# A change to a kernel

A Trainium2 kernel in raw Bass. Each change is traced through the code before it is run; then its result is given, and at the end why.

## The inputs

From the reference program:

~~~python
D_MODEL = 1024
BATCH = 1
SEQ = 512
DEPTH = 2
PLE_DIM = 256
EPS = 1e-6
BLOCK = 128
SB_HEADS = 8
SB_DIM = 64
SB_WIDTH = SB_HEADS * SB_DIM
HG_HEADS = 4
HG_DK = 128
HG_DV = 128
HG_QK = HG_HEADS * HG_DK
HG_V = HG_HEADS * HG_DV
HG_CHUNK = 64
AB_SPLITS = [SB_WIDTH] * 3 + [HG_QK] * 2 + [HG_V] * 2
AB_IN = sum(AB_SPLITS)
AB_OUT = SB_WIDTH + HG_V
SW_HEADS = 16
SW_KV_HEADS = 4
SW_DIM = 64
SW_GROUP = SW_HEADS // SW_KV_HEADS
WINDOW = 128
C_IN = (SW_HEADS + 2 * SW_KV_HEADS) * SW_DIM
C_OUT = SW_HEADS * SW_DIM
N_BUCKETS = 32
MAX_DISTANCE = 128
D_FF = 2816
CONV_W = 3
N_EVEN = (DEPTH + 1) // 2
N_ODD = DEPTH // 2
DEPTH_2 = 1
CHUNK = 64
Q_BLOCK = 128
DIFF_HEADS = 8
DIFF_DH = 64
DIFF_W = DIFF_HEADS * 2 * DIFF_DH
CH_HEADS = 8
CH_DH = 64
CH_W = CH_HEADS * CH_DH
CH_LEFT = 8
REL_CLIP = 128
PEER_HEADS = 8
PEER_NKEYS = 128
PEER_NEXP = PEER_NKEYS * PEER_NKEYS
PEER_DKEY = 128
PEER_TOPK = 16
PEER_BLOCK = 128
IN_COLS = sum(IN_SIZES)
_drawn_inputs = setup_inputs
def setup_inputs(seed=0):
    out = dict(first_inputs(seed))
    for name, value in second_inputs(seed + 1).items():
        if name != "x":
            out[name + "_2"] = value
    return out
def setup_inputs(seed=0):
    import zlib
    import numpy as np
    out = dict(_drawn_inputs(seed))
    spreads = {}
    factors = {'mix_norm': 3.307,
     'hg_out_norm': 5.742,
     'q_norm': 8.0,
     'k_norm': 8.0,
     'sinks': 8.0,
     'ffn_norm': 3.113,
     'ffn_conv_b': 3.078,
     'ple_norm': 8.0,
     'norm1_w_2': 6.333,
     'b_gate_2': 8.0,
     'diff_lq1_2': 8.0,
     'diff_lk1_2': 5.402,
     'diff_lq2_2': 4.599,
     'diff_lk2_2': 3.41,
     'diff_subln_w_2': 8.0,
     'chunk_rel_bias_2': 8.0,
     'norm2_w_2': 8.0,
     'peer_wq_2': 6.434,
     'peer_keys_2': 6.447,
     'peer_u_2': 7.09,
     'peer_v_2': 6.433,
     'final_norm_w_2': 2.782}
    for name, (base, spread) in spreads.items():
        noise = np.random.default_rng([zlib.crc32(name.encode()), seed]).standard_normal(out[name].shape)
        drawn = base * np.exp(spread * noise) if base else spread * noise
        out[name] = __import__('jax').numpy.asarray(drawn.astype(out[name].dtype))
    for name, factor in factors.items():
        out[name] = (out[name] * factor).astype(out[name].dtype)
    return out
~~~

## The kernel

This version passes the check below. Parts that the changes do not touch are left out, as marked.

~~~python
import math
from contextlib import ExitStack, contextmanager
import numpy as np
import concourse.bass as bass
import concourse.mybir as mybir
F32 = mybir.dt.float32
F32R = mybir.dt.float32r
U32 = mybir.dt.uint32
I32 = mybir.dt.int32
ACT = mybir.ActivationFunctionType
ALU = mybir.AluOpType
AX = mybir.AxisListType
P = 128
TOKENS = 512
BLOCKS = TOKENS // P
DENSE_BLOCKS = BLOCKS - 1
DENSE = DENSE_BLOCKS * P
D_MODEL = 1024
D_TILES = D_MODEL // P
# ... lines 20 to 36 left out
PEER_HEADS, PEER_KEYS, TOPK = 8, 128, 16
# ... lines 38 to 47 left out
    at, out = 0, {}
    for name, width in widths.items():
# ... lines 50 to 60 left out
    row, col = np.arange(P)[:, None], np.arange(P)[None, :]
# ... lines 62 to 89 left out
    def __init__(self, memory, tiles, low=None):
        self.memory, self.tiles = memory, tiles
# ... lines 92 to 102 left out
def cut(ap, start, size):
    return ap[:, bass.ds(start, size)]
# ... lines 105 to 119 left out
def split_product(k, out, left, right, start, stop):
    for n, (a, b) in enumerate(((0, 0), (1, 0), (0, 1))):
        last = k.nc.tensor.matmul(out, left[a], right[b], start=start and n == 0, stop=stop and n == 2,
                                  skip_group_check=True)
        if n == 0:
            begun = last
    return begun, last
class Core:
# ... lines 128 to 148 left out
        self.x_high, self.x_low, self.squared, self.summed, self.inverted = (
            self.sem(s) for s in ("operand_high", "operand_low", "squared", "squares_summed", "norm_inverted"))
# ... lines 151 to 157 left out
    def scope(self, at=None):
        before = self.pointer
        if at is not None:
            self.pointer = at
        yield
        self.pointer = before
    def take(self, columns, dtype=F32):
        self.named += 1
        at = self.arena + self.pointer
        self.pointer += (4 * columns + 31) // 32 * 32
        return self.nc.alloc_sbuf_tensor_at(f"memory_{self.named}", [P, columns], dtype, offset=at)[:, :]
# ... lines 169 to 171 left out
        before = self.counts.get(name, 0)
        self.counts[name] = before + count
        return before
    def sem(self, name):
        if self.period is None:
            return self.ctx.enter_context(self.nc.semaphore(name))
        self.period_sems.append(self.period.enter_context(self.nc.semaphore(name)))
        return self.period_sems[-1]
    def lasting(self, name):
        if name not in self.kept:
            self.kept[name] = self.ctx.enter_context(self.nc.semaphore(name))
        return self.kept[name]
# ... lines 184 to 187 left out
        stages, before = [], []
# ... lines 189 to 196 left out
        for period, _ in before:
# ... lines 198 to 208 left out
    def const(self, name):
        at, width = CONST_AT[name]
        return self.consts[:, at:at + width]
    def column(self, name, index=None):
        at, width = COLUMN_AT[name]
# ... lines 214 to 217 left out
        at = place * 2 * SLOT + n * P
# ... lines 219 to 242 left out
        self.memory = k.banks[:, index, :]
        self.before = k.users.get(index)
# ... lines 245 to 259 left out
        self.memory, self.before, self.free = k.banks[:, index, :], k.users.get(index), free
# ... lines 261 to 265 left out
    def __init__(self, k, memory, tiles, low=None):
        super().__init__(memory, tiles, low)
        self.k = k
        self.made_before = k.reserve("operand", tiles)
# ... lines 270 to 277 left out
    for kk in range(ktiles):
        if awaited:
            operand.await_tile(pe, kk)
        begun, last = split_product(k, bank.memory, weight(k, pe, first + kk), operand(kk), kk == 0, kk == ktiles - 1)
# ... lines 282 to 286 left out
    for n, kk in tiles:
        at = first + n * D_TILES + kk
# ... lines 289 to 292 left out
        begun, last = split_product(k, banks[n].memory, weight(k, pe, at), operand(kk), kk == 0, kk == D_TILES - 1)
# ... lines 294 to 298 left out
    def __init__(self, k, gain, memory, common, by_token=False):
        self.k, self.gain, self.memory, self.by_token = k, gain, memory, by_token
# ... lines 301 to 314 left out
        k.nc.scalar.activation(self.out.high(n), h, ACT.Copy, scale=k.column(self.gain, n)).then_inc(k.x_high, 1)
# ... lines 316 to 334 left out
        k.nc.tensor.matmul(self.sum_bank.memory, k.const("ones"), self.total, start=True,
                           stop=True).then_inc(k.filled, 1)
# ... lines 337 to 345 left out
        k.nc.scalar.activation(self.deviation, self.sum_bank.memory, ACT.Sqrt, bias=k.const("eps"),
                               scale=1.0 / D_MODEL).then_inc(k.freed["scalar"], 1)
# ... lines 348 to 361 left out
        self.work = [k.take(512) for _ in range(4)]
        self.rstd = k.take(512)
        self.embedding = k.take(PLE_TILES * 512)
        with k.scope(at=SMALL_AT):
# ... lines 366 to 374 left out
    with k.scope(at=B_AT):
# ... lines 376 to 405 left out
def normed_heads(k, normed, tiles, evacuate, parts, width, value_of, meet=False):
# ... lines 407 to 565 left out
    before = layer * D_TILES
# ... lines 567 to 630 left out
        with k.scope(at=X_AT + 16 * KB):
# ... lines 632 to 635 left out
        self.bank = Bank(self.k, "vector")
# ... lines 637 to 677 left out
    GROUPS = ((0, 512), (512, 512), (1024, 256))
# ... lines 679 to 682 left out
    def units(count, dtype=F32):
        return [k.take(512, dtype) for _ in range(count)]
    with k.scope(at=X_AT):
        values_b, values_a = units(BLOCKS), units(BLOCKS)
        part, softplus, behind_0, behind_1, odd_queries = (k.take(n) for n in (1280, 1280, 256, 128, 512))
    with k.scope(at=B_AT):
        queries_a, keys_a, queries_b, keep, decay, forget = (units(4) for _ in range(6))
        k_turned, to_end, from_start, states = units(4)
    gathered, gated, squares, silu_gate = k_turned, to_end, from_start, decay
    difference, scores = forget[0:2], forget[2:4]
    q_part, k_part = common.work[0:2], common.work[2:4]
    with k.scope(at=B_AT):
        stick_high, head_low, head_high, stick_low = (units(4, F32R) for _ in range(4))
    masks, weights = common.embedding, part
    with k.scope(at=SMALL_AT + 64):
# ... lines 698 to 711 left out
    (scored, absolute, exp_neg, log1p, summed, exponents, weighted, applied, half_high, half_low) = (
        k.sem("stick_" + s) for s in ("scored", "absolute", "exp_neg", "log1p", "softplus", "exponents", "weights",
                                      "applied", "half_high", "half_low"))
# ... lines 715 to 731 left out
    for t, count in enumerate(counts):
# ... lines 733 to 754 left out
        for kind, i, level in cross_uses(t):
# ... lines 756 to 769 left out
        at = BAND_AT[j]
# ... lines 771 to 781 left out
        mm = k.nc.tensor.matmul
# ... lines 783 to 847 left out
                    last = k.nc.tensor.transpose(bank[:, t], to_end[:, t], k.const("ident"))
# ... lines 849 to 877 left out
                last = k.nc.tensor.transpose(out_bank.memory[:, t], gathered[:, t], k.const("ident"))
# ... lines 879 to 938 left out
        for kk in range(D_TILES):
# ... lines 940 to 956 left out
        work = products()
# ... lines 958 to 980 left out
        for _ in work:
# ... lines 982 to 1009 left out
                v_.tensor_tensor_scan(decay[n][:, t], k.const("ones"), forget[n][:, t], 0.0, ALU.mult,
                                      ALU.add).then_inc(scanned, 1)
# ... lines 1012 to 1122 left out
        for n, buffer in enumerate(q_part + k_part):
# ... lines 1124 to 1139 left out
        for buffer in scores:
# ... lines 1141 to 1302 left out
        self.memory, self.at = k.take(count), 0
# ... lines 1304 to 1306 left out
def window_layer(k, common, normed, after_norm):
    STEPS, LAST, PAIRS, BAND = 32, 35, SW_HEADS // 2, 2 * P + 1
    with k.scope(at=X_AT):
# ... lines 1310 to 1312 left out
        turned = [k.take(512) for _ in range(3)]
    with k.scope(at=0):
        probs = [k.take(2 * BAND) for _ in range(3)]
    with k.scope(at=B_AT):
# ... lines 1317 to 1319 left out
    with k.scope(at=B_AT):
# ... lines 1321 to 1323 left out
    with k.scope(at=SMALL_AT + 64):
# ... lines 1325 to 1327 left out
     turned_up, copied, attended, squared, rooted, inverted) = (
# ... lines 1329 to 1353 left out
    score_banks = [Held(k, 2 + f, (biased, 2 * STEPS - 1 + f)) for f in range(2)]
# ... lines 1355 to 1373 left out
        mm = k.nc.tensor.matmul
# ... lines 1375 to 1425 left out
                    last = k.nc.tensor.transpose(cut(bank, f * 256 + at, P), cut(buffer(t, f), at, P), k.const("ident"))
# ... lines 1427 to 1484 left out
        work = products()
# ... lines 1486 to 1500 left out
        for _ in work:
# ... lines 1502 to 1680 left out
def branches(k, common, normed, after_norm):
    DIFF_STEPS, STEPS, LAST = 32, 48, 53
    with k.scope(at=X_AT):
# ... lines 1684 to 1689 left out
        gathered = [k.take(512) for _ in range(2)]
        third_turned = k.take(512)
    with k.scope(at=X_AT):
# ... lines 1693 to 1697 left out
    with k.scope(at=gate_at):
        merged_high = k.take(8 * 512, F32R)
    with k.scope(at=low_at):
        merged = Operand(k, merged_high, 8, k.take(8 * 512, F32R))
    with k.scope(at=SMALL_AT + 64):
        columns = Columns(k, 67)
    even, odd = common.work[0:3], [common.work[3], odd_buffer]
    turned = [cut(common.embedding, n * 512, 512) for n in range(2)] + [third_turned]
    bias = [cut(table, 1024 + n * 512, 512) for n in range(2)]
    shift, total, inverse, ratio, squares_sum, spread, factor, minus = (
        columns(n) for n in (4, 16, 8, 2, 8, 8, 8, 5))
# ... lines 1709 to 1746 left out
    score_banks = [Held(k, 2 + f, (biased, 2 * STEPS - 1 + f)) for f in range(2)]
# ... lines 1748 to 1751 left out
    last = [(Bank(k, "vector"), Bank(k, None, (gated_c, n + 1)), Bank(k, None, (k.x_low, merged.made_before + n + 1)))
            for n in range(D_TILES)]
# ... lines 1754 to 1880 left out
    def vector(dve):
# ... lines 1882 to 1905 left out
        def biased_scores(t, f):
# ... lines 1907 to 1911 left out
            v.tensor_tensor_reduce(out=buffer(t, f), in0=score_banks[f].memory[:, 0:(t % 4 + 1) * P], in1=bias_of(t, f),
                                   scale=1.0, scalar=3e38, op0=ALU.add, op1=ALU.min,
                                   accum_out=shift_of(t, f)).then_inc(biased, 1)
# ... lines 1915 to 1924 left out
        def evacuate_dense(n):
            out, scale = dense_place(n)
# ... lines 1927 to 1929 left out
        def size(group):
# ... lines 1931 to 2012 left out
    def scalar(act):
        a = k.nc.scalar
        def make_bias(head):
            if head >= 2:
                act.wait_ge(biased, 8 * (head - 1))
            a.activation(bias[head % 2], k.const("distance"), ACT.Copy,
                         scale=cut(k.const("slopes"), head, 1)).then_inc(bias_made, 1)
# ... lines 2020 to 2027 left out
        def exponent(t, f):
            act.wait_ge(biased, 2 * t + f + 1)
            a.activation(buffer(t, f), buffer(t, f), ACT.Exp, bias=shift_of(t, f), scale=-1.0,
                         accum_out=total_of(t, f)).then_inc(exped, 1)
# ... lines 2032 to 2045 left out
        def high(group):
            operand, n = (out_d, group) if group < 8 else (out_c, group - 8)
            act.wait_ge(turned_up, turn_uses[group] + 1)
            a.activation(operand.high(n), turn_banks[turn_uses[group] % 2].memory, ACT.Copy,
                         scale=k.column("subln", 0) if group < 8 else 1.0).then_inc(k.x_high, 1)
# ... lines 2051 to 2095 left out
def expert_layer(k, common, normed):
    SLOTS, UNITS = PEER_KEYS // 2, 2 * PEER_KEYS
# ... lines 2098 to 2119 stand in the diff
        hn = Operand(k, k.take(2 * D_TILES * TOKENS, F32R), D_TILES)
    key_table = common.embedding
    with k.scope(at=X_AT):
        scores = [k.take(lists * P), k.take(lists * P)]
        sums = [k.take(PEER_HEADS * TOPK * TOPK) for _ in range(2)]
# ... lines 2125 to 2131 stand in the diff
        row_col, row_col_f, chosen = k.take(2 * P), k.take(2 * P), k.take(3 * P)
        match = k.take(PEER_HEADS * TOPK * TOPK)
# ... lines 2134 to 2136 left out
    with k.scope(at=scratch_at):
        hots = [k.take(2 * BATCH * P) for _ in range(DEPTH)]
        expert_f, expert, share_of, hid, applied = (k.take(P) for _ in range(5))
        result_sums, deviation, rstd, spare = k.take(2 * BLOCKS), k.take(2 * BLOCKS), k.take(BLOCKS), k.take(8)
        gathered = [k.take(D_MODEL) for _ in range(2)]
# ... lines 2142 to 2151 left out
    with k.scope(at=B_AT):
        of_block = [k.take(D_MODEL) for _ in range(BLOCKS)]
    with k.scope(at=HN_AT):
        parts = [k.take(D_MODEL) for _ in range(2 * BLOCKS)]
    with k.scope(at=HN_AT):
        gain_row, results, last_result = k.take(D_MODEL), [k.take(D_MODEL) for _ in range(2)], k.take(D_MODEL)
    with k.scope(at=HN_AT + 16 * KB):
# ... lines 2159 to 2181 stand in the diff
        return cut(operand, n * DENSE, DENSE)
# ... lines 2183 to 2191 stand in the diff
            homes.append(LATE[(i - TAIL_FREE) % len(LATE)])
    uses, before = [], []
    for i, home in enumerate(homes):
        uses.append(homes[:i + 1].count(home))
        before.append(max([j for j in range(i) if homes[j] == home], default=None))
    (keys_in, normalised, scored, copied, order, exp_in, exp_out, chosen_ready, turned_up, emptied, activated, hot,
     weighted, made, matrix_copied, iota_placed, multiplied, high_made, ready, used, out_filled, gain_in, result_summed,
     result_sized, result_rooted, result_inverted, result_made, unit_begun, unit_high, residual_turned, residual_kept,
     tokens_turned, indexed, eaten, weighed, applied_made, scaled) = (k.lasting("experts_" + s) for s in (
         "keys_in", "normalised", "scored", "scores_copied", "order", "to_exp", "exped", "chosen", "turned", "emptied",
         "activated", "hot", "weighted", "made", "matrix_copied", "iota_placed", "multiplied", "high_made", "ready",
         "used", "out_filled", "gain_in", "result_summed", "result_sized", "result_rooted", "result_inverted",
         "result_made", "unit_begun", "unit_high", "residual_turned", "residual_kept", "tokens_turned", "indexed",
# ... lines 2205 to 2210 stand in the diff
    results_out = [k.lasting(f"experts_results_out_{n}") for n in range(2)]
    row_in = [k.lasting(f"experts_row_in_{n}") for n in range(len(gathered))]
# ... lines 2213 to 2219 left out
    score_banks = [Held(k, n, (matrix_copied, batches - 1 + n)) for n in range(2)]
# ... lines 2221 to 2227 left out
    tokens = k.banks[:, 6:8, :].rearrange("p b n -> p (b n)")
# ... lines 2229 to 2299 left out
    def tensor(pe):
        mm = k.nc.tensor.matmul
        def score(r, s):
# ... lines 2303 to 2317 left out
            last.then_inc(scored, 1)
        def turn_residual():
            for bank in token_banks:
                bank.await_free(pe)
            for n in range(D_TILES):
                last = mm(tokens[:, n * P:(n + 1) * P], cut(k.h, n * TOKENS + DENSE, P), k.const("ident"), start=True,
                          stop=True, skip_group_check=True)
            last.then_inc(residual_turned, 1)
        def turn_tokens():
# ... lines 2327 to 2333 stand in the diff
            bank = hidden_banks[n]
            bank.await_free(pe)
            unit_begins(pe, n)
# ... lines 2337 to 2353 stand in the diff
            last.then_inc(turned_up, 1)
        def matrix(g):
# ... lines 2356 to 2359 left out
            if g >= 2:
# ... lines 2361 to 2366 stand in the diff
                          start=True, stop=True, skip_group_check=True)
# ... lines 2368 to 2376 left out
        for n in range(PEER_KEYS):
            if n == 2:
                turn_tokens()
            for r in range(1, BLOCKS):
                if n in (SCORE_AT[r], SCORE_AT[r] + 1):
# ... lines 2382 to 2387 stand in the diff
        for b in range(DENSE_BLOCKS):
            for half in range(2):
                bank = out_banks[2 * b + half]
                bank.await_free(pe)
                for n in range(4):
                    mm(bank.memory[:, n * P:(n + 1) * P],
                       cut(k.h, (4 * half + n) * TOKENS + b * P, P), k.const("ident"), start=n == 0, stop=False,
                       skip_group_check=True)
# ... lines 2396 to 2402 left out
        for e in range(PEER_KEYS - 2):
            unit_begins(pe, PEER_KEYS + e)
            pe.wait_ge(ready, e + 1)
            for b in range(DENSE_BLOCKS):
                for half in range(2):
                    begun, last = apply(e, b, half)
# ... lines 2409 to 2414 left out
        for b in range(DENSE_BLOCKS):
            for half in range(2):
                begun, _ = apply(PEER_KEYS - 2, b, half)
                if b == 0 and half == 0:
                    release_unit(begun, UNITS - 2)
                _, last = apply(PEER_KEYS - 1, b, half)
# ... lines 2421 to 2434 stand in the diff
                v.tensor_tensor(applied, applied, share_of, ALU.mult).then_inc(applied_made, 1)
                dve.wait_ge(applied_made, 1)
            dve.wait_ge(eaten, i)
            v.scalar_tensor_tensor(out=tokens, in0=row, scalar=cut(applied, j, 1), in1=tokens if j else residual,
                                   op0=ALU.mult, op1=ALU.add).then_inc(eaten, 1)
    def vector(dve):
        v = k.nc.vector
# ... lines 2442 to 2449 stand in the diff
                dve.wait_ge(k.x_low, hn.made_before + n - 1)
            v.scalar_tensor_tensor(out=y, in0=cut(k.h, n * 512, 512), scalar=k.column(normed.gain, n), in1=common.rstd,
# ... lines 2452 to 2468 stand in the diff
                def of(memory, n, size):
                    return memory[:, n * size:(n + 1) * size]
                for n in range(count):
# ... lines 2472 to 2504 left out
            for s in range(2):
# ... lines 2506 to 2510 left out
                then(v.tensor_reduce(chosen[:, s * P:(s + 1) * P], match.rearrange("p (n c) -> p n c", c=TOPK), AX.X,
                                     ALU.add))
            if sparse_block:
# ... lines 2514 to 2523 stand in the diff
            v.tensor_tensor(share.rearrange("p (h r) -> p h r", h=PEER_HEADS), exps,
                            inverse.unsqueeze(2).broadcast_to(by_head), ALU.mult).then_inc(chosen_ready, 1)
# ... lines 2526 to 2556 left out
        def gated_low(e):
            dve.wait_ge(high_made, e + 1)
            v.tensor_tensor(operand_low(e % 4), gated[e % 2], operand_high(e % 4).bitcast(F32),
                            ALU.subtract).then_inc(ready, 1)
        def value_low(unit):
# ... lines 2562 to 2564 left out
            dve.wait_ge(unit_high, unit + 1)
            v.tensor_tensor(low, raw, high.bitcast(F32), ALU.subtract).then_inc(k.weights_ready[place], PIECES // 2)
        normed.vector_invert(dve)
        for n in range(D_TILES):
            query_banks[n].await_filled(dve)
            v.tensor_tensor(queries.rearrange("p (b h t) -> p h b t", b=BLOCKS, h=PEER_HEADS)[:, n],
                            by_block(query_banks[n].memory), by_block(common.rstd), ALU.mult).then_inc(k.freed["vector"], 1)
            normalise(n)
            if n:
# ... lines 2574 to 2581 stand in the diff
            one_hot(g)
            consume(len(share(IN_MATRIX, g, batches)))
# ... lines 2584 to 2586 left out
        for e in range(PEER_KEYS):
            gate(e)
            if e:
                gated_low(e - 1)
                if by_vector(PEER_KEYS + e - 1):
                    value_low(PEER_KEYS + e - 1)
            consume(max(0, planned(PEER_KEYS + e + 1) - sparse_done[0]))
# ... lines 2594 to 2604 stand in the diff
            dve.wait_ge(result_summed, 2 * n + 2)
            v.tensor_tensor(deviation[:, n:n + 1], result_sums[:, 2 * n:2 * n + 1], result_sums[:, 2 * n + 1:2 * n + 2],
                            ALU.add).then_inc(result_sized, 1)
# ... lines 2608 to 2622 left out
    def scalar(act):
# ... lines 2624 to 2633 left out
        def copy_scores(r, s):
            act.wait_ge(scored, 2 * r + s + 1)
            if r and s == 0:
                act.wait_ge(order, first_steps[r - 1] + 2)
            for n in range(2):
                a.activation(scores[0][:, (2 * s + n) * 512:(2 * s + n + 1) * 512], score_banks[n].memory,
                             ACT.Copy).then_inc(copied, 1)
        def keep_residual():
            act.wait_ge(residual_turned, 1)
            act.wait_ge(k.x_low, hn.made_before + D_TILES)
            for n in range(2):
                a.activation(residual[:, n * 512:(n + 1) * 512], token_banks[n].memory, ACT.Copy).then_inc(residual_kept, 1)
        def activate(n):
            bank, buffer = hidden_banks[n], buffers[n // 2 % 2]
# ... lines 2648 to 2661 stand in the diff
        def copy_matrix(g):
            portion = g // per_portion
# ... lines 2664 to 2668 left out
            a.activation(by_key[:, :, at:at + BATCH],
                         score_banks[g % 2].memory.rearrange("p (n t) -> p n t", t=BATCH),
                         ACT.Copy).then_inc(matrix_copied, 1)
# ... lines 2672 to 2675 left out
        def scale_rows(g):
            act.wait_ge(hot, g + 1)
            for t in range(BATCH):
                row = cut(hots[g % DEPTH], t * P, P)
                a.activation(row, row, ACT.Copy, scale=cut(turned, 2 * DENSE + g * BATCH + t, 1)).then_inc(scaled, 1)
        act.dma_start(key_table, k.dram["peer_keys"]).then_inc(keys_in, 16)
# ... lines 2682 to 2688 stand in the diff
        copy_scores(0, 0)
        copy_scores(0, 1)
# ... lines 2691 to 2693 left out
        for n in range(PEER_KEYS):
            for r in range(1, BLOCKS):
                if n in (SCORE_AT[r], SCORE_AT[r] + 1):
                    copy_scores(r, n - SCORE_AT[r])
                if n == TURN_AT[r]:
                    empty_choices(r)
# ... lines 2700 to 2706 stand in the diff
                    a.activation(exped_s, shifted, ACT.Exp).then_inc(exp_out, 1)
            activate(n)
# ... lines 2709 to 2715 left out
        for p in range(2):
            act.wait_ge(hidden_written[p], 16 * ((PEER_KEYS - GROUP) // 4))
        for e in range(PEER_KEYS):
            if e == 0:
                act.wait_ge(eaten, max(i for i in range(DOTS) if homes[i] in ASKED[len(ALWAYS):]) + 1)
            if e == 2:
# ... lines 2722 to 2728 stand in the diff
                act.wait_ge(used, e - 3)
            a.activation(operand_high(e % 4), gated[e % 2], ACT.Copy).then_inc(high_made, 1)
            if e == 1:
                unit_split(PEER_KEYS + 2)
            if e >= 3:
                unit_split(PEER_KEYS + e)
        a.activation(spare[:, 0:1], k.const("eps"), ACT.Sqrt)
# ... lines 2736 to 2742 stand in the diff
                             accum_out=result_sums[:, 2 * n + half:2 * n + half + 1]).then_inc(result_summed, 1)
            act.wait_ge(result_sized, n + 1)
            a.activation(deviation[:, BLOCKS + n:BLOCKS + n + 1], deviation[:, n:n + 1], ACT.Sqrt, bias=k.const("eps"),
                         scale=1.0 / D_MODEL).then_inc(result_rooted, 1)
# ... lines 2747 to 2752 left out
        a.activation(half, half, ACT.Copy, scale=rstd[:, n:n + 1]).then_inc(last_scaled, 1)
# ... lines 2754 to 2769 left out
    def pool_part(pool):
        issued = [0]
        def fetch(i):
            home = homes[i]
            if i == 0:
                pool.wait_ge(indexed, 1)
            if uses[i] == 1:
                if home == 2 or home in ASKED[len(ALWAYS):]:
                    pool.wait_ge(scored, 2 if home == 2 else 2 * (home - len(ALWAYS)) + 4)
                if home in (3, 4):
                    pool.wait_ge(tokens_turned, 1)
                if home >= AFTER_HIDDEN:
# ... lines 2782 to 2792 stand in the diff
                                      cut(high, n * PIECE, PIECE).bitcast(F32),
                                      ALU.subtract).then_inc(k.weights_ready[unit_place(unit)[0]], 1)
        for unit in range(UNITS):
            if not by_vector(unit):
                pool.wait_ge(unit_high, unit + 1)
                k.hold(pool)
# ... lines 2799 to 2814 stand in the diff
    first_steps = [0]
    for r in range(BLOCKS):
        first_steps.append(first_steps[-1] + (21 if ORDER[r] == DENSE_BLOCKS else 20))
    return [Stage(tensor, vector, scalar)]
def load_inputs(k):
    PARTS = [(0, 1), (1, 1), (2, 2), (4, 2), (6, 2)]
# ... lines 2821 to 2824 left out
    def load_part(eng, n):
        at, count = PARTS[n]
        eng.dma_start(cut(k.h, at * 512, count * 512), cut(k.dram["x"], at * 512, count * 512)).then_inc(x_in[n], 16)
# ... lines 2828 to 2844 left out
def program(nc, dram):
    ctx = ExitStack()
    with ctx:
# ... lines 2848 to 2852 left out
        with k.scope(at=HN_AT):
            hn = k.take(2 * D_TILES * TOKENS, F32R)
# ... lines 2855 to 2908 left out
        def _(pool):
            def split(place, turn, by_piece=False):
# ... lines 2911 to 2925 left out
                ahead = 0
                if by_piece:
# ... lines 2928 to 2932 left out
                    ahead = 2
# ... lines 2934 to 3034 left out
def build(nc, shapes):
    dram = {n: nc.dram_tensor(f"in_{n}", s, F32, kind="ExternalInput").ap() for n, s in shapes.items()}
    dram["out"] = nc.dram_tensor("out_0", (TOKENS, D_MODEL), F32, kind="ExternalOutput").ap()
    dram["window_rows"] = nc.dram_tensor("window_rows", (SW_HEADS, P, BUCKET_ROWS), F32).ap()
    dram["chunk_rows"] = nc.dram_tensor("chunk_rows", (CH_HEADS, P, TOKENS + P - 1), F32).ap()
    dram["hidden"] = nc.dram_tensor("hidden", (PEER_KEYS // 2, P, 2 * DENSE), F32).ap()
    dram["routing"] = nc.dram_tensor("routing", (DENSE // 32, P, PEER_KEYS, 32), F32).ap()
# ... lines 3042 to 3051 left out
~~~

## The check

Each version is built for the chip and then run in the instruction-level simulator with its race detector on. The run must end, and the outputs must be finite and agree with the reference within bounds. A version can fail by a data race, a semaphore race, a deadlock, NaN or inf, wrong values, a read of memory that it has not written, or a refusal by the build. The simulator fills memory that was never written with NaN and refuses most reads of bytes that still belong to an earlier tile. The race detector takes semaphore waits and drains, with what follows from them, as order. Queue order serves between TensorE's matmuls and transposes, except in the row-tile case below; on another engine it does not order a compute instruction's write after an earlier compute instruction's read, whatever the distance. It also counts as data races, when nothing orders them, two engines on one PSUM bank and 32-partition quadrant, reads included; two matmuls from different row tiles of one tiling mode into one bank and quadrant; and two Pool instructions in which different Q7 cores both read or both write the same 16 partitions, the cores being counted from each operand's start partition. A wait on an engine's compute instruction covers its earlier compute instructions. Most reads of SBUF or PSUM bytes last written under another tensor's name are refused, padding included.

## Change 1, to the kernel above

~~~diff
--- before.py
+++ after.py
@@ -2098,22 +2098,33 @@
     BATCH, DEPTH, PORTION, GROUP, GROUPS_KEPT = 4, 4, 32, 4, 3
     batches, per_portion, portions = DENSE // BATCH, PORTION // BATCH, DENSE // PORTION
     lists = 2 * PEER_HEADS
-    ORDER = [DENSE_BLOCKS] + list(range(DENSE_BLOCKS))
+    ORDER = [DENSE_BLOCKS, DENSE_BLOCKS - 1] + list(range(DENSE_BLOCKS - 1))
     RESULT_ORDER = [DENSE_BLOCKS] + list(range(DENSE_BLOCKS))
-    DOTS = P
-    SCORE_AT, EXP_AT, TURN_AT = [0, 8, 27, 50], [15, 38, 60, 82], [None, 45, 67, 84]
-    MATRIX_FIRST, MATRIX_COUNT = 85, 34
-    IN_ROUTE, IN_MATRIX, BEFORE_GATES = [0, 22, 22, 22], 50, 12
+    PICKED, GROUPS = 16, P // 16
+    WIDE, FIRST_PICKED = DENSE - PICKED, P - PICKED
+    DOTS = P + PICKED
+    ROWS = DOTS + P
+    SCORE_AT, EXP_AT, TURN_AT = [0, 8, 20, 46], [10, 32, 54, 77], [None, 40, 63, 83]
+    MATRIX_FIRST, MATRIX_COUNT = 84, 34
+    IN_ROUTE, IN_MATRIX, BEFORE_GATES = [0, 26, 27, 27], 52, 12
+    PICKED_AT, NUMBERS_AT, TOKENS_AT, FACTORS_AT = 50, 42, 50, 73
+    STEP_TIMES = [32, 116, 148, 193, 201, 224, 252, 315, 343, 375, 378, 382, 405, 428, 451, 474, 497, 520]
     SPARSE_END = 123
     def planned(unit):
-        marks = [(19, 0), (42, 22), (64, 44), (84, 66), (118, 116), (125, DOTS), (PEER_KEYS + 3, DOTS),
-                 (PEER_KEYS + SPARSE_END, 2 * DOTS)]
+        marks = [(10, 0), (34, 26), (57, 53), (80, 80), (117, 132), (125, DOTS), (PEER_KEYS + 3, DOTS),
+                 (PEER_KEYS + SPARSE_END, ROWS)]
         if unit <= marks[0][0]:
             return 0
         for (u0, c0), (u1, c1) in zip(marks, marks[1:]):
             if unit <= u1:
                 return c0 + (c1 - c0) * (unit - u0) // (u1 - u0)
         return marks[-1][1]
+    def job(i):
+        if i >= DOTS:
+            return "value", i - DOTS
+        if PICKED_AT <= i < PICKED_AT + PICKED:
+            return "picked", i - PICKED_AT
+        return "sparse", i if i < PICKED_AT else i - PICKED
     def share(total, n, count):
         return range(n * total // count, (n + 1) * total // count)
     with k.scope(at=HN_AT):
@@ -2125,7 +2136,9 @@
     with k.scope(at=B_AT):
         queries = k.take(D_TILES * TOKENS)
         turned = k.take(3 * DENSE)
-        buffers = [k.take(2 * DENSE) for _ in range(2)]
+        buffer_pair = k.take(4 * DENSE)
+        buffers = [cut(buffer_pair, n * 2 * DENSE, 2 * DENSE) for n in range(2)]
+        ones = buffer_pair.rearrange("p (n t) -> p n t", t=DENSE)[:, :, WIDE:DENSE]
         scratch_at = k.pointer
         best, index = (k.take(lists * TOPK) for _ in range(2))
         picked, pick, shifted, exped_s = (k.take(PEER_HEADS * TOPK) for _ in range(4))
@@ -2159,23 +2172,34 @@
         squares = [k.take(512) for _ in range(2)]
     gathered += [of_block[DENSE_BLOCKS], parts[DENSE_BLOCKS], parts[BLOCKS + DENSE_BLOCKS]]
     ALWAYS = list(range(len(gathered)))
-    gathered += of_block[0:DENSE_BLOCKS]
+    gathered += [of_block[b] for b in ORDER[1:]]
+    picked_tokens = gathered[-1]
     ASKED = ALWAYS + list(range(len(ALWAYS), len(gathered)))
     gathered += [parts[5], parts[6]]
     LATE = ALWAYS + [len(gathered) - 2, len(gathered) - 1]
     AFTER_HIDDEN = len(gathered) - 2
     gathered += [parts[0], parts[1], parts[2], parts[4]]
     APPLIED = LATE + list(range(len(gathered) - 4, len(gathered)))
-    TAIL_FREE = 2 * DOTS - 24
+    TAIL_FREE = ROWS - 24
     residual = k.nc.alloc_sbuf_tensor_at("experts_residual", [P, D_MODEL], F32, offset=k.arena)[:, :]
     gated = [cut(x, 0, DENSE) for x in common.work[2:4]]
     three, quad = [P, BATCH, P], [P, PEER_HEADS, TOPK, TOPK]
     best4 = best.rearrange("p (s h r) -> p h s r", h=PEER_HEADS, s=2)
     def by_block(x):
         return x.rearrange("p (b t) -> p b t", t=P)
-    def hn_tile(side, n):
-        half = cut(hn.memory, side * D_TILES * TOKENS, D_TILES * TOKENS)
-        return half.rearrange("p (b k t) -> p k b t", b=BLOCKS, k=D_TILES)[:, n]
+    def hn_dense(side, n, width=DENSE, at=0):
+        return cut(hn.memory, side * D_TILES * TOKENS + n * DENSE + at, width)
+    def hn_sparse(side, n):
+        return cut(hn.memory, side * D_TILES * TOKENS + D_TILES * DENSE + n * P, P)
+    def repeated(x):
+        return x.unsqueeze(1).broadcast_to([P, GROUPS, PICKED])
+    def by_group(x):
+        return x.rearrange("p (q t) -> p q t", t=PICKED)
+    numbers, picked_hid, picked_factor, group_mask, token_mask = (
+        cut(common.work[2], at, size) for at, size in ((0, PICKED), (16, PICKED), (32, PICKED), (48, GROUPS), (64, PICKED)))
+    chooser, all_numbers, spread, placed = (cut(common.work[3], n * P, P) for n in range(4))
+    with k.scope(at=0):
+        picked_sum = k.take(D_MODEL)
     def by_scalar(g):
         return g % 3 != 2
     def operand_high(n):
@@ -2183,9 +2207,10 @@
     def operand_low(n):
         return cut(operand, (4 + n) * DENSE, DENSE)
     homes = []
-    for i in range(2 * DOTS):
+    for i in range(ROWS):
         if i < DOTS:
-            homes.append(ASKED[i % (6 if i < 12 else 7 if i < 33 else 8 if i < 112 else len(ALWAYS))])
+            last_picked = PICKED_AT + PICKED
+            homes.append(ASKED[i % (6 if i < 18 else 7 if i < last_picked else 8 if i < 128 else len(ALWAYS))])
         elif i < TAIL_FREE:
             homes.append(APPLIED[(i - DOTS) % len(APPLIED)])
         else:
@@ -2205,6 +2230,10 @@
          "sparse_eaten", "weighed", "applied_made", "scaled"))
     last_weighed, last_made, last_scaled, last_half_out = (
         k.lasting("experts_last_" + s) for s in ("weighed", "made", "scaled", "half_out"))
+    (ones_placed, picked_summed, masks_made, numbered, spread_copied, numbers_made, picked_turned, picked_kept,
+     factors_made, factors_placed, factors_turned, picked_weighed) = (k.lasting("experts_" + s) for s in (
+         "ones_placed", "picked_summed", "masks_made", "numbered", "spread_copied", "numbers_made", "picked_turned",
+         "picked_kept", "factors_made", "factors_placed", "factors_turned", "picked_weighed"))
     hidden_written = [k.lasting(f"experts_hidden_written_{n}") for n in range(2)]
     stored = [k.lasting(f"experts_stored_{n}") for n in range(2)]
     group_in = [k.lasting(f"experts_group_in_{n}") for n in range(GROUPS_KEPT)]
@@ -2327,7 +2356,7 @@
             pe.wait_ge(residual_kept, 2)
             for n in range(D_TILES):
                 for side in range(2):
-                    last = mm(tokens[:, n * P:(n + 1) * P], hn_tile(side, n)[:, DENSE_BLOCKS].bitcast(F32),
+                    last = mm(tokens[:, n * P:(n + 1) * P], hn_sparse(side, n).bitcast(F32),
                               k.const("ident"), start=side == 0, stop=side == 1, skip_group_check=True)
             last.then_inc(tokens_turned, 1)
         def hidden(n):
@@ -2337,17 +2366,40 @@
             for kk in range(D_TILES):
                 if n == 0:
                     hn.await_tile(pe, kk)
-                begun, last = split_product(k, by_block(cut(bank.memory, 0, DENSE)),
+                begun, last = split_product(k, cut(bank.memory, 0, WIDE),
                                             k.tile(unit_place(n)[0], n % 2 * D_TILES + kk),
-                                            [hn_tile(side, kk)[:, 0:DENSE_BLOCKS] for side in range(2)], kk == 0, kk == D_TILES - 1)
+                                            [hn_dense(side, kk, WIDE) for side in range(2)], kk == 0, kk == D_TILES - 1)
                 if kk == 0:
                     release_unit(begun, n)
             last.then_inc(k.filled, 1)
+        def turn_picked():
+            pe.wait_ge(copied, 4 * BLOCKS)
+            pe.wait_ge(picked_summed, 1)
+            for n in range(D_TILES):
+                last = mm(score_banks[n // 4].memory[:, n % 4 * P:(n % 4 + 1) * P],
+                          cut(picked_sum, n * P, P), k.const("ident"), start=True, stop=True,
+                          skip_group_check=True)
+            last.then_inc(picked_turned, 1)
+        def spread_numbers():
+            pe.wait_ge(masks_made, 3)
+            pe.wait_ge(numbered, 1)
+            mm(score_banks[0].memory[:, 3 * P:4 * P], chooser, all_numbers, start=True,
+               stop=True, skip_group_check=True)
+        def turn_factors():
+            pe.wait_ge(factors_placed, 1)
+            mm(score_banks[1].memory[:, 0:PICKED], placed, token_mask, start=True, stop=True,
+               skip_group_check=True).then_inc(factors_turned, 1)
         def turn_choices(r):
             pe.wait_ge(copied, 4 * min(r + 2, BLOCKS))
             pe.wait_ge(chosen_ready, r + 1)
             if r >= 2:
                 pe.wait_ge(emptied, 3 * (r - 1))
+            if r == 1:
+                spread_numbers()
+            if r == 2:
+                pe.wait_ge(picked_kept, 2)
+            if r == BLOCKS - 1:
+                turn_factors()
             for n in range(3):
                 last = k.nc.tensor.transpose(score_banks[0].memory[:, n * P:(n + 1) * P], chosen[:, n * P:(n + 1) * P],
                                              k.const("ident"))
@@ -2361,6 +2413,7 @@
                 pe.wait_ge(matrix_copied, g - 1)
             else:
                 pe.wait_ge(emptied, 3 * DENSE_BLOCKS)
+                pe.wait_ge(picked_weighed, 1)
             by_key = score_banks[g % 2].memory.rearrange("p (n t) -> p t n", t=BATCH)
             for t in range(BATCH):
                 last = mm(by_key[:, t, :], cut(hots[g % DEPTH], t * P, P), cut(hots[g % DEPTH], (BATCH + t) * P, P),
@@ -2382,6 +2435,8 @@
                     score(r, n - SCORE_AT[r])
                 if n == TURN_AT[r]:
                     turn_choices(r)
+            if n == TOKENS_AT:
+                turn_picked()
             hidden(n)
             for g in matrix_after.get(n, ()):
                 matrix(g)
@@ -2421,14 +2476,17 @@
                 last.then_inc(out_filled, 1)
     def sparse(dve, i):
         v = k.nc.vector
-        j = i % DOTS
+        kind, j = job(i)
         row = gathered[homes[i]]
         dve.wait_ge(row_in[homes[i]], 16 * uses[i])
         if i == 0:
             dve.wait_ge(tokens_turned, 1)
-        if i < DOTS:
-            v.tensor_tensor_reduce(out=row, in0=row, in1=tokens, scale=1.0, scalar=0.0, op0=ALU.mult, op1=ALU.add,
-                                   accum_out=cut(hid, j, 1)).then_inc(eaten, 1)
+        if i == PICKED_AT:
+            dve.wait_ge(picked_kept, 2)
+        if kind != "value":
+            of, to = (tokens, hid) if kind == "sparse" else (picked_tokens, picked_hid)
+            v.tensor_tensor_reduce(out=row, in0=row, in1=of, scale=1.0, scalar=0.0, op0=ALU.mult, op1=ALU.add,
+                                   accum_out=cut(to, j, 1)).then_inc(eaten, 1)
         else:
             if j == 0:
                 dve.wait_ge(weighed, 1)
@@ -2442,8 +2500,42 @@
         steps_done, sparse_done = [0], [0]
         def consume(count):
             for _ in range(count):
+                if sparse_done[0] == NUMBERS_AT:
+                    take_numbers()
                 sparse(dve, sparse_done[0])
                 sparse_done[0] += 1
+        def prepare_picked():
+            dve.wait_ge(k.x_low, hn.made_before + D_TILES)
+            v.tensor_tensor(picked_sum.rearrange("p (n q t) -> p n q t", q=GROUPS, t=PICKED),
+                            *(cut(hn.memory, side * D_TILES * TOKENS, D_TILES * DENSE).rearrange(
+                                "p (n t) -> p n t", t=DENSE)[:, :, WIDE:DENSE].bitcast(F32).unsqueeze(2).broadcast_to(
+                                    [P, D_TILES, GROUPS, PICKED]) for side in range(2)),
+                            ALU.add).then_inc(picked_summed, 1)
+            ident = k.const("ident")
+            v.tensor_copy(by_group(chooser), repeated(ident[:, FIRST_PICKED:P])).then_inc(masks_made, 1)
+            v.tensor_reduce(group_mask, by_group(ident), AX.X, ALU.add).then_inc(masks_made, 1)
+            v.tensor_reduce(token_mask, ident.rearrange("p (q t) -> p t q", t=PICKED), AX.X, ALU.add).then_inc(masks_made, 1)
+        def of_group(x):
+            return x.unsqueeze(2).broadcast_to([P, GROUPS, PICKED])
+        def take_numbers():
+            dve.wait_ge(spread_copied, 1)
+            dve.wait_ge(masks_made, 3)
+            v.tensor_tensor(by_group(spread), by_group(spread), of_group(group_mask), ALU.mult).then_inc(numbers_made, 1)
+            dve.wait_ge(numbers_made, 1)
+            v.tensor_reduce(picked_hid, spread.rearrange("p (q j) -> p j q", j=PICKED), AX.X, ALU.add).then_inc(numbers_made, 1)
+            dve.wait_ge(numbers_made, 2)
+            v.tensor_copy(numbers.bitcast(U32), picked_hid).then_inc(numbers_made, 1)
+            dve.wait_ge(numbers_made, 3)
+        def place_factors():
+            dve.wait_ge(factors_made, 1)
+            v.tensor_tensor(by_group(placed), picked_factor.unsqueeze(1).broadcast_to([P, GROUPS, PICKED]),
+                            of_group(group_mask), ALU.mult).then_inc(factors_placed, 1)
+        def weigh_picked():
+            dve.wait_ge(factors_turned, 1)
+            dve.wait_ge(emptied, 6)
+            shares_picked = cut(turned, 2 * DENSE + WIDE, PICKED)
+            v.tensor_tensor(shares_picked, shares_picked, score_banks[1].memory[:, 0:PICKED],
+                            ALU.mult).then_inc(picked_weighed, 1)
         def normalise(n):
             y = common.work[n % 2]
             if n >= 2:
@@ -2452,17 +2544,21 @@
                                    op0=ALU.mult, op1=ALU.mult).then_inc(normalised, 1)
         def normalised_low(n):
             dve.wait_ge(k.x_high, hn.made_before + n + 1)
-            v.tensor_tensor(hn_tile(1, n), by_block(common.work[n % 2]), hn_tile(0, n).bitcast(F32), ALU.subtract).then_inc(k.x_low, 1)
+            y = common.work[n % 2]
+            v.tensor_tensor(hn_dense(1, n), y[:, 0:DENSE], hn_dense(0, n).bitcast(F32), ALU.subtract)
+            v.tensor_tensor(hn_sparse(1, n), y[:, DENSE:TOKENS], hn_sparse(0, n).bitcast(F32), ALU.subtract).then_inc(k.x_low, 1)
         def route(r):
-            step, left = [0], [IN_ROUTE[r]]
+            step, left, counting = [0], [IN_ROUTE[r]], [IN_ROUTE[r] > 0]
             sparse_block = ORDER[r] == DENSE_BLOCKS
             def then(instruction):
                 steps_done[0] += 1
                 step[0] += 1
                 instruction.then_inc(order, 1)
-                if left[0] > 2 and (r > 1 or step[0] > 1):
-                    consume(1)
-                    left[0] -= 1
+                if counting[0] and step[0] <= len(STEP_TIMES):
+                    goal = IN_ROUTE[r] * STEP_TIMES[step[0] - 1] // STEP_TIMES[-1]
+                    count = max(0, goal - (IN_ROUTE[r] - left[0])) if r > 1 or step[0] > 1 else 0
+                    consume(count)
+                    left[0] -= count
                 dve.wait_ge(order, steps_done[0])
                 k.hold(dve)
             def ranked(count, width, values, spare, top, where):
@@ -2514,10 +2610,13 @@
                 then(v.scalar_tensor_tensor(out=expert_f, in0=chosen[:, 0:P], scalar=float(PEER_KEYS),
                                             in1=chosen[:, P:2 * P], op0=ALU.mult, op1=ALU.add))
                 v.tensor_copy(expert.bitcast(U32), expert_f).then_inc(indexed, 1)
+            if r == 1:
+                v.scalar_tensor_tensor(out=all_numbers, in0=chosen[:, 0:P], scalar=float(PEER_KEYS), in1=chosen[:, P:2 * P],
+                                       op0=ALU.mult, op1=ALU.add).then_inc(numbered, 1)
             consume(left[0])
             dve.wait_ge(exp_out, r + 1)
             exps = exped_s.rearrange("p (h r) -> p h r", h=PEER_HEADS)
-            left[0] = 0
+            left[0], counting[0] = 0, False
             then(v.tensor_reduce(total, exps, AX.X, ALU.add))
             then(v.reciprocal(inverse, total))
             share = share_of if sparse_block else chosen[:, 2 * P:3 * P]
@@ -2574,8 +2673,13 @@
                 normalised_low(n - 1)
         normalised_low(D_TILES - 1)
         scratch_bank.await_free(dve)
+        v.memset(ones, 1.0).then_inc(ones_placed, 1)
         for r in range(BLOCKS):
             route(r)
+            if r == 0:
+                prepare_picked()
+        place_factors()
+        weigh_picked()
         dve.wait_ge(emptied, 3 * DENSE_BLOCKS)
         dve.wait_ge(iota_placed, 2)
         for g in range(batches):
@@ -2594,11 +2698,11 @@
         gated_low(PEER_KEYS - 1)
         if by_vector(UNITS - 1):
             value_low(UNITS - 1)
-        consume(2 * DOTS - sparse_done[0])
+        consume(ROWS - sparse_done[0])
         dve.wait_ge(gain_in, 16)
         for n, b in enumerate(RESULT_ORDER):
             if n == BLOCKS - 1:
-                dve.wait_ge(eaten, 2 * DOTS)
+                dve.wait_ge(eaten, ROWS)
                 dve.wait_ge(result_summed, 2 * n + 1)
                 v.tensor_tensor(last_result[:, 0:512], k.banks[:, 2 * b, :], gain_row[:, 0:512],
                                 ALU.mult).then_inc(last_weighed, 1)
@@ -2648,14 +2752,16 @@
             if n % 2 == 0 and n >= 4:
                 act.wait_ge(hidden_written[n // 2 % 2], 16 * (n // 4))
             bank.await_filled(act)
-            a.activation(buffer[:, n % 2 * DENSE:(n % 2 + 1) * DENSE], cut(bank.memory, 0, DENSE),
-                         ACT.Gelu).then_inc(activated, 1)
+            a.activation(cut(buffer, n % 2 * DENSE, WIDE), cut(bank.memory, 0, WIDE), ACT.Gelu).then_inc(activated, 1)
             if n % 2 and n < PEER_KEYS - GROUP:
                 act.wait_ge(activated, n + 1)
+                act.wait_ge(ones_placed, 1)
                 act.dma_start(k.dram["hidden"][n // 2], buffer).then_inc(hidden_written[n // 2 % 2], 16)
         def empty_choices(r):
             b = ORDER[r]
             act.wait_ge(turned_up, r)
+            if r == 1:
+                a.activation(spread, score_banks[0].memory[:, 3 * P:4 * P], ACT.Copy).then_inc(spread_copied, 1)
             for n in range(3):
                 a.activation(cut(turned, n * DENSE + b * P, P), score_banks[0].memory[:, n * P:(n + 1) * P],
                              ACT.Copy).then_inc(emptied, 1)
@@ -2682,7 +2788,9 @@
         normed.scalar_root(act)
         for n in range(D_TILES):
             act.wait_ge(normalised, n + 1)
-            a.activation(hn_tile(0, n), by_block(common.work[n % 2]), ACT.Copy).then_inc(k.x_high, 1)
+            y = common.work[n % 2]
+            a.activation(hn_dense(0, n), y[:, 0:DENSE], ACT.Copy)
+            a.activation(hn_sparse(0, n), y[:, DENSE:TOKENS], ACT.Copy).then_inc(k.x_high, 1)
             if n == 5:
                 unit_split(0)
                 unit_split(1)
@@ -2700,7 +2808,16 @@
                     if r == BLOCKS - 1:
                         a.activation(iota, k.const("iota"), ACT.Copy).then_inc(iota_placed, 1)
                         act.wait_ge(emptied, 3 * DENSE_BLOCKS)
+                        act.wait_ge(picked_weighed, 1)
                         a.activation(shares, cut(turned, 2 * DENSE, DENSE), ACT.Copy).then_inc(iota_placed, 1)
+            if n == TOKENS_AT:
+                act.wait_ge(picked_turned, 1)
+                for half in range(2):
+                    a.activation(picked_tokens[:, half * 512:(half + 1) * 512], score_banks[half].memory,
+                                 ACT.Copy).then_inc(picked_kept, 1)
+            if n == FACTORS_AT:
+                act.wait_ge(eaten, PICKED_AT + PICKED)
+                a.activation(picked_factor, picked_hid, ACT.Gelu).then_inc(factors_made, 1)
             for r in range(BLOCKS):
                 if n == EXP_AT[r]:
                     act.wait_ge(exp_in, r + 1)
@@ -2722,7 +2839,7 @@
                 act.wait_ge(eaten, DOTS)
                 a.activation(applied, hid, ACT.Gelu).then_inc(weighed, 1)
             if e == SPARSE_END:
-                act.wait_ge(eaten, max(i for i in range(2 * DOTS) if homes[i] > LATE[-1]) + 1)
+                act.wait_ge(eaten, max(i for i in range(ROWS) if homes[i] > LATE[-1]) + 1)
                 act.dma_start(gain_row, k.dram["final_row"]).then_inc(gain_in, 16)
             act.wait_ge(multiplied, e + 1)
             if e >= 4:
@@ -2736,7 +2853,7 @@
         for n, b in enumerate(RESULT_ORDER):
             for half in range(2):
                 if n == 0:
-                    act.wait_ge(eaten, 2 * DOTS)
+                    act.wait_ge(eaten, ROWS)
                 else:
                     act.wait_ge(out_filled, 2 * b + half + 1)
                 a.activation(squares[half], k.banks[:, 2 * b + half, :], ACT.Square,
@@ -2782,11 +2899,14 @@
                     hidden_banks[-1].await_filled(pool)
             if before[i] is not None:
                 pool.wait_ge(eaten, before[i] + 1)
+            kind, j = job(i)
+            if i == PICKED_AT:
+                pool.wait_ge(numbers_made, 3)
             table = k.dram["peer_u"] if i < DOTS else k.dram["peer_v"]
-            j = i % DOTS
+            of = numbers if kind == "picked" else expert
             k.nc.gpsimd.indirect_dma_start(
                 gathered[home], None, table,
-                bass.IndirectOffsetOnAxis(ap=expert[:, j:j + 1].bitcast(U32), axis=0)).then_inc(row_in[home], 16)
+                bass.IndirectOffsetOnAxis(ap=of[:, j:j + 1].bitcast(U32), axis=0)).then_inc(row_in[home], 16)
         def make_low(unit, n):
             raw, high, low = halves(unit)
             k.nc.gpsimd.tensor_tensor(cut(low, n * PIECE, PIECE), cut(raw, n * PIECE, PIECE),
@@ -2799,16 +2919,16 @@
                 for n in range(PIECES // 2):
                     make_low(unit, n)
             if unit < PEER_KEYS:
-                ahead = 4 if unit < 32 else 5 if unit < 54 else 6
-                goal = planned(unit - 3) + ahead if unit > 20 else 0
+                ahead = 4 if unit < 34 else 5 if unit < 70 else 6
+                goal = planned(unit - 3) + ahead if unit > 13 else 0
             else:
-                goal = min(2 * DOTS, planned(unit) + 8)
+                goal = min(ROWS, planned(unit) + 8)
             if unit < PEER_KEYS + 3:
                 goal = min(goal, DOTS + len(ALWAYS))
             while issued[0] < goal:
                 fetch(issued[0])
                 issued[0] += 1
-        while issued[0] < 2 * DOTS:
+        while issued[0] < ROWS:
             fetch(issued[0])
             issued[0] += 1
     k.expert_pool = pool_part
~~~

### Trace

1. Hunks in order.
- Constants: ORDER becomes [3, 2, 0, 1]; PICKED 16, GROUPS 8, WIDE 368, FIRST_PICKED 112, DOTS 144, ROWS 272; new `job(i)`.
- `buffers` become cuts of `buffer_pair`, with the strided view `ones`.
- `gathered` takes `of_block[2]`, `[0]`, `[1]`; `picked_tokens` is `of_block[1]`.
- `hn_tile` is split into dense and sparse layouts.
- Small names are cut from `common.work[2]` and `[3]`; `picked_sum = k.take(D_MODEL)` at scope 0.
- `homes` gets new moduli; twelve semaphores are added.
- Tensor: narrower hidden, `turn_picked`, `spread_numbers`, `turn_factors` on score banks 0 and 1, and a wait in `matrix`.
- Vector: picked dots, number making, factor placing, paced routing, `ones` memset.
- Scalar: narrower Gelu, spread copy, picked copy, factor Gelu, two-part high writes.
- Pool: `numbers` as offsets, new goals, ROWS.

2. Operand layout. High: `a.activation(hn_dense(0, n), y[:, 0:DENSE], ACT.Copy)`, then the sparse copy with `k.x_high`. Low: two subtracts, the second counted on `k.x_low`. For n=0, dense takes columns 0..383 and sparse 3072..3199; for n=7, 2688..3071 and 3968..4095. They tile 4096 columns without overlap. Only the second instruction increments, but by the check's rule a wait on it covers the earlier one. Step closes.

3. Does the hidden DMA carry uninitialised columns? Gelu writes columns 0..367 of each half, and `ones` covers 368..383 of all four halves. `act.wait_ge(ones_placed, 1)` precedes each `act.dma_start(k.dram["hidden"]...)`. No Gelu overwrites those columns, so the ones last into units 126 and 127.

4. Picked indices. WIDE..383 is the last 16 tokens of block 2, and ORDER[1]=2, so route(1) makes those choices. `all_numbers` is written there with `numbered`, and `spread_numbers` waits `masks_made` 3 and `numbered` 1. The matrix `chooser` repeats identity columns 112..127, so output row m is token 112 + m%16. Multiplying by `group_mask` and summing over q in `take_numbers` leaves each partition its own rank. `numbers_made` reaches 3 before fetch(50), by `if i == PICKED_AT: pool.wait_ge(numbers_made, 3)`. The chain is ordered.

5. Could home 7 (`picked_tokens`) be refilled too early? For i < 66 the modulus is at most 7, so homes are 0..6. The first use of home 7 is i=71 (71 % 8). Its `before` is None, so it has no eaten wait of its own. However i=66 has home 66 % 8 = 2, and i=65 had 65 % 7 = 2, so `pool.wait_ge(eaten, before[i] + 1)` waits for 66 before fetch(66). Pool issues 71 later. The picked dots 50..65 are thus finished; it closes on that reuse.

6. The ACT copy into `picked_tokens` overlaps `queries` bytes. `turn_picked` waits `copied` 16, so all score matmuls are done, and ACT waits `picked_turned` 1. The vector waits `picked_kept` 2 at i=50. Closed.

7. PSUM. Bank 0 columns 384..511 take the spread at r=1. ACT copies them before the `emptied` increments, and r=2's transposes wait `emptied` 3. `turn_picked` comes after `copied` 16, whose last copies ACT makes at n=47, behind `empty_choices(1)` at n=40. r=2 waits `picked_kept` 2. `turn_factors` writes bank 1, the vector waits `factors_turned`, and `matrix(0)` and `matrix(1)` follow `picked_weighed`. No collision is seen.

8. Deadlock. Job 42 falls in route(2) and needs `spread_copied`, made by ACT at n=40. ACT at n=73 waits `eaten` 66. Routes 1 and 2 consume 53, and route 3 reaches 66 before its final `exp_out` wait for n=77. Pool at unit 73 has a goal of planned(70)+6, above 66. No cycle appears.

9. Who owns the bytes of `picked_sum`? `take` uses `at = self.arena + self.pointer`, and `with k.scope(at=0)` sets the pointer to 0. So `picked_sum` is [128, 1024] F32 at `k.arena`, 4096 bytes per partition. The context line `residual = k.nc.alloc_sbuf_tensor_at("experts_residual", [P, D_MODEL], F32, offset=k.arena)` names the same 4096 bytes. Are the lifetimes disjoint?

10. `residual` is written by `keep_residual`, two halves counted on `residual_kept`. PE's `turn_tokens`, called at n=2, waits `residual_kept` 2, so both halves are written before PE can go on to hidden(2). ACT reaches its n=10 exponent only after activating hidden results beyond that point. The vector's route(0) waits `exp_out` 1, and only then does `prepare_picked` write `picked_sum`. The order is therefore fixed: residual first, `picked_sum` over it. The two writes do not race, because that wait covers ACT's earlier instructions.

11. Is `residual` read after that? The value branch of `sparse` has `in1=tokens if j else residual`. At i=144, `job` gives ("value", 0), so j=0 and `residual` is read. That happens in the gates phase, long after route(0). The bytes were last written under the name that `k.take` gave `picked_sum`. PE waits for `residual_kept` 2 at n=2, so the printed keeping of the residual precedes the overwrite, and no printed line writes it again. The read meets another tile's data on every schedule. Were it allowed, the last block's residual would become repeated normalised activations.

12. Remaining: `work[2]` and `work[3]` are reused by `gated` only after `weigh_picked` on the same vector stream, which waits `factors_turned`. The Pool reads of `numbers` complete before `eaten` 66. Nothing earlier in the run fails in the printed lines. The certain fault is the read of `residual` at row 144; the expectation is a refusal of that read, ahead of any comparison of wrong values.

Verdict before the run: it reads memory that it has not written, or goes out of bounds (chance of passing: 5 in 100).

### Result

The version read memory that it had not written, or went out of bounds.

~~~text
RuntimeError: Attempt to read data for sbuf tensor experts_residual_252 (id: 212) accessed memory that's potentially conflicting with
  - memory_204_253 (line 168, 
~~~

## Trying a fix

Steps 9 to 11 found it. `experts_residual_252` is `residual`; the next number, `memory_204_253`, is presumably `picked_sum`, though the message is cut there. A repair needs 4096 bytes dead until PE reads them: `picked_tokens`, free after `scored` 8, provided the sum moves there from route(0).

~~~diff
--- before.py
+++ after.py
@@ -2199,6 +2199,5 @@
         cut(common.work[2], at, size) for at, size in ((0, PICKED), (16, PICKED), (32, PICKED), (48, GROUPS), (64, PICKED)))
     chooser, all_numbers, spread, placed = (cut(common.work[3], n * P, P) for n in range(4))
-    with k.scope(at=0):
-        picked_sum = k.take(D_MODEL)
+    picked_sum = picked_tokens
     def by_scalar(g):
         return g % 3 != 2
@@ -2503,8 +2502,9 @@
                 if sparse_done[0] == NUMBERS_AT:
                     take_numbers()
+                    sum_picked()
                 sparse(dve, sparse_done[0])
                 sparse_done[0] += 1
-        def prepare_picked():
-            dve.wait_ge(k.x_low, hn.made_before + D_TILES)
+        def sum_picked():
+            dve.wait_ge(scored, 2 * BLOCKS)
             v.tensor_tensor(picked_sum.rearrange("p (n q t) -> p n q t", q=GROUPS, t=PICKED),
                             *(cut(hn.memory, side * D_TILES * TOKENS, D_TILES * DENSE).rearrange(
@@ -2512,4 +2512,6 @@
                                     [P, D_TILES, GROUPS, PICKED]) for side in range(2)),
                             ALU.add).then_inc(picked_summed, 1)
+        def prepare_picked():
+            dve.wait_ge(k.x_low, hn.made_before + D_TILES)
             ident = k.const("ident")
             v.tensor_copy(by_group(chooser), repeated(ident[:, FIRST_PICKED:P])).then_inc(masks_made, 1)
~~~

`residual` keeps its bytes. The sum enters query block 1 after all eight score groups, and ACT overwrites it only after `picked_turned`. The new risk is deadlock: the vector engine now waits for PE's n=47 before job 42. By then it is at step 9 of route(2), `order` 50, while ACT's last score copies need 43; Pool needs only about 33 eaten rows for unit 46. A race or wrong value beyond row 144 could still show. Chance of passing: 77 in 100.

The patched version passed the check.

The run confirms that the residual read is accepted, the vector engine's new wait for `scored` 8 does not deadlock, and outputs stay within bounds; the patched version was not run on a chip. It cures the fault: the sum no longer lies on `residual`, and ACT writes the turned tokens over it only after PE has read it. The deadlock argument before the run rests partly on the body of `score`, which is left out; the pass bears it out in the simulator. It gives up the early sum after `route(0)`; the vector engine must now meet PE's n=47 scores before job 42. The message is cut before it could tie its second name to a variable; the pass once `picked_sum` had moved bears that reading out.

## Why change 1 failed

The check's text gives the rule: most reads of SBUF or PSUM bytes last written under another tensor's name are refused, and this read is one of them. Before the change, no printed line of `expert_layer` placed another tensor at `k.arena` between the keeping of `residual` and its read, then at row 128; `probs` of `window_layer`, also taken under `k.scope(at=0)`, belongs to another layer.

A chip would be harmed: the accumulation into `tokens` would start from repeated activations instead of the residual, by the code (not run).

The trace in hindsight. The forecast before the first run was right, for the true cause; steps 9 to 11 decided it.

Step 4 is false where it says the mask and sum leave "each partition its own rank". `spread.rearrange("p (q j) -> p j q", j=PICKED)` reduced over q leaves sixteen numbers per partition, one for each `j`, matching `numbers` of PICKED columns.

Other numbers recount correctly: `before[66]` is 65, so `eaten` 66; the first use of home 7 after the picked dots is 71; planned(70)+6 is 74.

Step 11's claim that nothing rewrites `residual` covers printed lines only. The refusal settles that doubt, since the bytes were still foreign at the read. The patched version's pass shows no further fault in the paths of steps 2 to 8, though it tests none of them alone.

To carry over. When a change adds a scratch tensor at a fixed place, such as `k.scope(at=0)`, resolve its byte range and list every other name whose bytes overlap that range, with its reads, however late in the run. Most reads of those bytes that follow the scratch write need a fresh write under their own name in between.
